# A change to a kernel

A Trainium2 kernel in Tile. Each change is traced through the code before it is run; then its result is given, and at the end why.

## The inputs

From the reference program:

~~~python
D_MODEL = 2048
BATCH = 1
SEQ = 256
DEPTH = 1
GRID_W = 64
CTX_LEN = 256
NA_HEADS = 8
NA_HEAD_DIM = 128
NA_WIDTH = NA_HEADS * NA_HEAD_DIM
NA_KH_MAX = 8
NA_KW = 16
FT_GROUPS = 4
FT_GROUP_DIM = 128
FT_WIDTH = FT_GROUPS * FT_GROUP_DIM
POOL_WINDOWS = (2, 4, 8, 16)
POOL_GROUP_DIM = 128
POOL_WIDTH = len(POOL_WINDOWS) * POOL_GROUP_DIM
SC_WIDTH = 512
SC_CONV = 3
N_BRANCH = 4
IN_WIDTH = 3 * NA_WIDTH + FT_WIDTH + POOL_WIDTH + 3 * SC_WIDTH
D_FF = 256 * math.ceil(8 * D_MODEL / (3 * 256))
N_MOD = 6
RMS_EPS = 1e-6
kernel_name = 'hybrid_natten_fnet_pool_shortconv_dit'
_drawn_inputs = setup_inputs
def setup_inputs(seed: int = 0) -> dict:
    key = jax.random.key(seed)
    ks = jax.random.split(key, 32)
    f32 = jnp.float32
    L = DEPTH
    D = D_MODEL
    def nrm(k, shape, scale):
        return jax.random.normal(k, shape, f32) * scale
    return {
        'x': nrm(ks[0], (BATCH, SEQ, D), 1.0),
        'c': nrm(ks[1], (BATCH, D), 1.0),
        'ctx': nrm(ks[2], (BATCH, CTX_LEN, D), 1.0),
        'c_ctx': nrm(ks[3], (D,), 1.0),
        'w_mod': nrm(ks[4], (L, D, N_MOD * D), D ** -0.5),
        'b_mod': nrm(ks[5], (L, N_MOD * D), 0.01),
        'norm1_w': 1.0 + nrm(ks[6], (L, D), 0.05),
        'w_in': nrm(ks[7], (L, D, IN_WIDTH), D ** -0.5),
        'q_norm_w': 1.0 + nrm(ks[8], (L, NA_HEAD_DIM), 0.05),
        'k_norm_w': 1.0 + nrm(ks[9], (L, NA_HEAD_DIM), 0.05),
        'rpb': nrm(ks[10], (L, NA_HEADS, 2 * NA_KH_MAX - 1, 2 * NA_KW - 1), 0.5),
        'w_pool': nrm(ks[11], (L, len(POOL_WINDOWS), POOL_GROUP_DIM, POOL_GROUP_DIM), POOL_GROUP_DIM ** -0.5),
        'pool_scale': 1.0 + nrm(ks[12], (L, POOL_WIDTH), 0.05),
        'conv_w': nrm(ks[13], (L, SC_CONV, SC_WIDTH), SC_CONV ** -0.5),
        'w_gate': nrm(ks[14], (L, N_BRANCH, D, D), D ** -0.5),
        'w_pa': nrm(ks[15], (L, NA_WIDTH, D), NA_WIDTH ** -0.5),
        'w_pb': nrm(ks[16], (L, FT_WIDTH, D), FT_WIDTH ** -0.5),
        'w_pc': nrm(ks[17], (L, POOL_WIDTH, D), POOL_WIDTH ** -0.5),
        'w_pd': nrm(ks[18], (L, SC_WIDTH, D), SC_WIDTH ** -0.5),
        'w_o': nrm(ks[19], (L, D, D), D ** -0.5),
        'norm2_w': 1.0 + nrm(ks[20], (L, D), 0.05),
        'w_ffn_gate': nrm(ks[21], (L, D, D_FF), D ** -0.5),
        'w_ffn_up': nrm(ks[22], (L, D, D_FF), D ** -0.5),
        'w_ffn_down': nrm(ks[23], (L, D_FF, D), D_FF ** -0.5),
    }
def setup_inputs(seed=0):
    import zlib
    import numpy as np
    out = dict(_drawn_inputs(seed))
    spreads = {}
    factors = {'ctx': 2.671,
     'b_mod': 2.836,
     'q_norm_w': 8.0,
     'k_norm_w': 8.0,
     'rpb': 5.824,
     'pool_scale': 4.224,
     'norm2_w': 2.701}
    for name, (base, spread) in spreads.items():
        noise = np.random.default_rng([zlib.crc32(name.encode()), seed]).standard_normal(out[name].shape)
        drawn = base * np.exp(spread * noise) if base else spread * noise
        out[name] = jnp.asarray(drawn.astype(out[name].dtype))
    for name, factor in factors.items():
        out[name] = (out[name] * factor).astype(out[name].dtype)
    return out
~~~

## The kernel

This version passes the check below.

~~~python
from contextlib import ExitStack, nullcontext
import concourse.bass as bass
import concourse.tile as tile
from concourse import mybir
from concourse.masks import make_identity
from concourse._compat import with_exitstack
F32 = mybir.dt.float32
F32R = mybir.dt.float32r
AF = mybir.ActivationFunctionType
ALU = mybir.AluOpType
AX = mybir.AxisListType
PSUM = bass.MemoryType.PSUM
P = 128
D = 2048
S = 256
NT = S // P
KT = D // P
INW = 5632
FF = 5632
NH = 8
GRID_W = 64
FG_LEAD = 4
LEFT = 6
WIN = 5 * 31 + GRID_W
ROWS = S // GRID_W
EPS = 1e-6
HALF = S + 2
LOAD_AT = 8
NORM2_AHEAD = 300
WO_TAIL = 8
NRAW = 5
NMRAW = 5
LAG = 3
NU = 34
CHUNKS = (1, 1, 2, 4, 4, 4)
R_C, R_CC, R_N1, R_N2, R_QN, R_KN, R_PS, R_CV, R_END = 0, 16, 32, 48, 64, 65, 66, 70, 82
@with_exitstack
def block_kernel(ctx: ExitStack, tc: tile.TileContext, t_in, out):
    nc = tc.nc
    x_d, ctx_d = t_in["x"], t_in["ctx"]
    w_mod, w_in = t_in["w_mod"], t_in["w_in"]
    const = ctx.enter_context(tc.tile_pool(name="const", bufs=1))
    up = ctx.enter_context(tc.tile_pool(name="up", bufs=1))
    wp = ctx.enter_context(tc.tile_pool(name="wp", bufs=1))
    sm = ctx.enter_context(tc.tile_pool(name="sm", bufs=1))
    psa = ctx.enter_context(tc.tile_pool(name="psa", bufs=4, space=PSUM))
    pst = ctx.enter_context(tc.tile_pool(name="pst", bufs=4, space=PSUM))
    def U(name, dtype=F32):
        return up.tile([P, 1024], dtype, tag="u", name=name, bufs=NU)
    def half(name, dtype=F32):
        return sm.tile([P, 512], dtype, tag="half", name=name, bufs=4)
    def acc_ps(name):
        return psa.tile([P, 512], F32, tag="acc", name=name)
    def tr_ps(name):
        return pst.tile([P, 512], F32, tag="tr", name=name)
    def raw_tile(name):
        return wp.tile([P, 1024], F32, tag="raw", name=name, bufs=NRAW)
    def mod_tile(name):
        return wp.tile([P, 1024], F32, tag="mraw", name=name, bufs=NMRAW)
    def split(src, name, shape, roomy=False):
        n = 1
        for s_ in shape:
            n *= s_
        assert n <= 1024
        if roomy:
            hi, lo = U(name + "h", F32R), U(name + "l", F32R)
        else:
            hi = wp.tile([P, 1024], F32R, tag="hi", name=name + "h", bufs=3)
            lo = wp.tile([P, 1024], F32R, tag="lo", name=name + "l", bufs=3)
        if len(shape) == 2:
            hv = hi[:, :n].rearrange("p (a b) -> p a b", a=shape[0])
            lv = lo[:, :n].rearrange("p (a b) -> p a b", a=shape[0])
        else:
            hv, lv = hi[:, :n], lo[:, :n]
        state["act"] = nc.scalar.copy(hv, src)
        state["dve"] = nc.vector.tensor_tensor(lv, src, hv.bitcast(F32), ALU.subtract)
        return hv, lv
    def mm3(ps, xh, xl, wh, wl, first, last):
        nc.tensor.matmul(ps, lhsT=xh, rhs=wh, start=first, stop=False)
        nc.tensor.matmul(ps, lhsT=xh, rhs=wl, start=False, stop=False)
        state["pe"] = nc.tensor.matmul(ps, lhsT=xl, rhs=wh, start=False, stop=last)
        state["pes"].append(state["pe"])
    def gemm(xT, w, row0, nk, col0, name, tail=1, inside=(), lead=1):
        pieces = []
        ps = [acc_ps(f"{name}_ps{t}") for t in range(NT)]
        for k0 in range(0, nk, 2):
            raw = raw_tile(f"{name}_w{k0}")
            rv = raw.rearrange("p (k f) -> p k f", k=2)
            r = row0 + k0 * P
            nc.sync.dma_start(
                rv, w[r:r + 2 * P, col0:col0 + 512].rearrange("(k p) f -> p k f", p=P))
            pump()
            wh, wl = split(rv, f"{name}_{k0}", (2, 512),
                           k0 + 2 * tail >= nk and tail > 1 or 6 <= k0 < 2 * lead)
            pieces += [(k0 + j, wh[:, j, :], wl[:, j, :]) for j in range(2)]
            next_step()
            if k0 == 4:
                for do in inside:
                    do()
            if k0 < 2 * lead - 2:
                continue
            if k0 == 2 * lead - 2 and lead > 1:
                tiles = [(p_, t) for t in range(NT) for p_ in pieces]
                pieces = []
            elif k0 + 2 * tail < nk:
                tiles = [(p_, t) for p_ in pieces for t in range(NT)]
                pieces = []
            elif k0 == nk - 2:
                tiles = [(p_, t) for t in range(NT) for p_ in pieces]
            else:
                continue
            for (kt, h_, l_), t in tiles:
                xh, xl = xT(kt)
                sl = slice(t * P, (t + 1) * P)
                mm3(ps[t], xh[:, sl], xl[:, sl], h_, l_, kt == 0, kt == nk - 1)
        return ps
    def tsplit(hi, lo, src):
        nc.scalar.copy(hi, src)
        nc.vector.tensor_tensor(lo, src, hi.bitcast(F32), ALU.subtract)
    steps = []
    jobs = []
    state = {"tick": 0, "hold": True, "pes": []}
    def behind(*sets):
        stack = ExitStack()
        for key in sets:
            stack.enter_context(tc.issue_after(evicted[key].ins))
        return stack
    def pin(engine):
        return tc.issue_after(state[engine].ins)
    def pump():
        state["tick"] += 3
        if state["tick"] >= 5:
            state["tick"] -= 5
            if jobs and not state["hold"]:
                jobs.pop(0)()
    def next_step():
        if steps:
            steps.pop(0)()
    packA = sm.tile([R_END, P], F32, name="packA")
    nc.sync.dma_start(packA, t_in["packA"])
    xtok = {}
    def load_tokens(which, src):
        for t in range(NT):
            for hf in range(2):
                xtok[which, t, hf] = U(f"{which}_tok{t}{hf}")
                state["load"] = nc.sync.dma_start(xtok[which, t, hf],
                                                  src[t * P:(t + 1) * P, hf * 1024:(hf + 1) * 1024])
    load_tokens("x", x_d)
    packB = sm.tile([96, P], F32, name="packB")
    nc.sync.dma_start(packB, t_in["packB"])
    ident = const.tile([P, P], F32, name="ident")
    make_identity(nc, ident)
    ones = const.tile([P, P], F32R, name="ones")
    nc.vector.tensor_scalar(ones, ident, 0.0, 1.0, ALU.mult, ALU.add)
    mhalf = const.tile([P, 1], F32, name="mhalf")
    nc.gpsimd.memset(mhalf, -0.5)
    colA = const.tile([P, R_END], F32, name="colA")
    colB = const.tile([P, 96], F32, name="colB")
    pt = tr_ps("ps_colA")
    nc.tensor.transpose(pt[:, :R_END], packA, ident[:R_END, :R_END])
    nc.vector.tensor_copy(colA, pt[:, :R_END])
    cs = const.tile([P, 2, KT], F32, name="cs")
    sg = sm.tile([P, 2 * KT], F32, name="sg")
    nc.scalar.activation(sg, colA[:, R_C:R_N1], AF.Sigmoid)
    nc.vector.tensor_tensor(cs.rearrange("p r k -> p (r k)"), sg, colA[:, R_C:R_N1], ALU.mult)
    cst = const.tile([P, KT, 32], F32, name="cst")
    nc.gpsimd.memset(cst, 0.0)
    nc.vector.tensor_copy(cst[:, :, 0:2], cs.rearrange("p r k -> p k r"))
    pt = tr_ps("ps_colB")
    nc.tensor.transpose(pt[:, :96], packB, ident[:96, :96])
    nc.vector.tensor_copy(colB, pt[:, :96])
    qks = const.tile([P, 2], F32, name="qks")
    nc.vector.tensor_scalar(qks[:, 0:1], colA[:, R_QN:R_QN + 1], float(P) ** -0.5, None, ALU.mult)
    nc.vector.tensor_copy(qks[:, 1:2], colA[:, R_KN:R_KN + 1])
    modA = const.tile([P, KT, 2], F32, name="modA")
    modB = const.tile([P, KT, 2], F32, name="modB")
    def mod1(kt0, nk):
        nf = nk * P
        box = {}
        def part(k0):
            if k0 == 0:
                box["ps"] = tr_ps(f"mod1_ps{kt0}")
            ps = box["ps"]
            kn = 4 // nk
            rvs = []
            for ka in range(k0, k0 + 4, kn):
                raw = mod_tile(f"mod1_w{kt0}_{ka}")
                nc.sync.dma_start(raw, t_in["mod1"][kt0 * KT // 4 + ka * nk // 4])
                rvs.append(raw.rearrange("p (k s f) -> p k s f", k=kn, s=2))
            for j in range(4):
                kk = k0 + j
                nc.tensor.matmul(
                    ps[32 * j:32 * j + 32, :2 * nf],
                    lhsT=cst[:, kk, :],
                    rhs=rvs[j // kn][:, j % kn, :, :].rearrange("p s f -> p (s f)"),
                    start=k0 == 0, stop=k0 == KT - 4)
        def finish():
            ps = box["ps"]
            msb = half(f"msb{kt0}")
            nc.vector.tensor_copy(msb[:, :2 * nf], ps[:, :2 * nf])
            pt_ = tr_ps(f"mod1_t{kt0}")
            for i in range(2 * nk):
                nc.tensor.transpose(pt_[:, i * P:(i + 1) * P], msb[:, i * P:(i + 1) * P], ident)
            red = sm.tile([P, 2, nk, 2], F32, tag=f"red{nk}", name=f"red{kt0}", bufs=2)
            nc.vector.tensor_reduce(
                red.rearrange("p s k r -> p (s k) r"),
                pt_[:, :2 * nf].rearrange("p (i j r) -> p i r j", j=4, r=32)[:, :, 0:2, :],
                AX.X, ALU.add)
            for s_ in range(2):
                nc.vector.tensor_tensor(
                    red[:, s_], red[:, s_],
                    colB[:, s_ * KT + kt0:s_ * KT + kt0 + nk].unsqueeze(2).to_broadcast([P, nk, 2]),
                    ALU.add)
            nc.vector.tensor_copy(modB[:, kt0:kt0 + nk, :], red[:, 0])
            nc.vector.scalar_tensor_tensor(
                modA[:, kt0:kt0 + nk, :], red[:, 1], 1.0,
                colA[:, R_N1 + kt0:R_N1 + kt0 + nk].unsqueeze(2).to_broadcast([P, nk, 2]),
                ALU.add, ALU.mult)
        return [lambda k0=k0: part(k0) for k0 in range(0, KT, 4)] + [finish]
    def rstd_of(ss, out_, n, scale):
        nc.vector.tensor_scalar(ss, ss, scale, EPS, ALU.mult, ALU.add)
        nc.gpsimd.tensor_tensor(out_, ss, mhalf.to_broadcast([P, n]), ALU.pow)
    def norm_input(which):
        ssq = sm.tile([P, NT, 2], F32, name=f"ssq_{which}")
        rs = sm.tile([P, NT], F32, name=f"rs_{which}")
        def squares(t):
            for hf in range(2):
                scr = U(f"scr_{which}{t}{hf}")
                nc.scalar.activation(scr, xtok[which, t, hf], AF.Square,
                                     accum_out=ssq[:, t, hf:hf + 1])
        def scale(t):
            ss = sm.tile([P, 1], F32, tag="ss1", name=f"ss_{which}{t}", bufs=2)
            nc.vector.tensor_tensor(ss, ssq[:, t, 0:1], ssq[:, t, 1:2], ALU.add)
            rstd_of(ss, rs[:, t:t + 1], 1, 1.0 / D)
            for hf in range(2):
                nc.vector.tensor_scalar(xtok[which, t, hf], xtok[which, t, hf], rs[:, t:t + 1],
                                        None, ALU.mult)
        return [lambda do=do, t=t: do(t) for t in range(NT) for do in (squares, scale)]
    hxh = [None] * 4
    hxl = [None] * 4
    hc = {}
    def make_h(kt, r, which):
        q, j = divmod(kt, 4)
        if r == 0:
            if hxh[q] is None:
                hxh[q] = U(f"hxh{q}", F32R).rearrange("p (k t) -> p k t", k=4)
                hxl[q] = U(f"hxl{q}", F32R).rearrange("p (k t) -> p k t", k=4)
            hi, lo = hxh[q][:, j, :], hxl[q][:, j, :]
        else:
            hi, lo = hc[kt]
        ps = tr_ps(f"h_tp{which}{kt}")
        c0 = (kt % 8) * P
        for t in range(NT):
            nc.tensor.transpose(ps[:, t * P:(t + 1) * P], xtok[which, t, kt // 8][:, c0:c0 + P], ident)
        a_, b_ = modA[:, kt, r:r + 1], modB[:, kt, r:r + 1]
        nc.scalar.activation(hi, ps[:, :S], AF.Identity, bias=b_, scale=a_)
        hf = sm.tile([P, S], F32, tag="hf", name=f"hf{which}{kt}", bufs=2)
        nc.vector.tensor_scalar(hf, ps[:, :S], a_, b_, ALU.mult, ALU.add)
        nc.vector.tensor_tensor(lo, hf, hi.bitcast(F32), ALU.subtract)
    def hx(kt):
        return hxh[kt // 4][:, kt % 4, :], hxl[kt // 4][:, kt % 4, :]
    xin = [None] * 11
    evicted = {}
    cin = [None] * 6
    def evict(ps, dst, first, g, t):
        if first:
            ins = (nc.vector.tensor_copy if (g + t) % 2 else nc.scalar.copy)(dst, ps)
            evicted.setdefault((g, t), ins)
        else:
            nc.vector.tensor_tensor(dst, dst, ps, ALU.add)
    def in_groups(kt0, nk, c0, cw):
        first = kt0 == 0
        kn, cn = min(nk, 2), 1024 // min(nk, 2)
        done = {}
        for c in range(c0, c0 + cw, cn):
            pw = min(cn, c0 + cw - c)
            for ka in range(0, nk, kn):
                raw = raw_tile(f"in_w{kt0}_{c}_{ka}")
                rv = raw[:, :kn * pw].rearrange("p (k f) -> p k f", k=kn)
                r = (kt0 + ka) * P
                with tc.issue_after(state["load"].ins) if first and c == 2048 else nullcontext():
                    nc.sync.dma_start(
                        rv, w_in[r:r + kn * P, c:c + pw].rearrange("(k p) f -> p k f", p=P))
                with behind(*{1024: ((7, 0), (7, 1)), 2048: ((9, 0), (9, 1))}.get(c, ())
                            if first else ()):
                    wh, wl = split(rv, f"in{kt0}_{c}_{ka}", (kn, pw))
                for gc in range(0, pw, 512):
                    done.setdefault(c + gc, []).append(
                        (ka, ka + kn, wh[:, :, gc:gc + 512], wl[:, :, gc:gc + 512]))
        todo = [(gc // 512, which) for gc in done
                for which in (("x", "c") if 2 <= gc // 512 < 6 else ("x",))]
        if first:
            todo.sort(key=lambda gw: gw[1] == "c")
        for g, which in todo:
            store = xin if which == "x" else cin
            if first:
                store[g] = U(f"in_{which}{g}").rearrange("p (t f) -> p t f", t=NT)
            for t in range(NT):
                next_step()
                ps = acc_ps(f"in_ps{which}{kt0}_{g}_{t}")
                sl = slice(t * P, (t + 1) * P)
                for ka, kb, wh, wl in done[g * 512]:
                    for kk in range(ka, kb):
                        hi, lo = hx(kt0 + kk) if which == "x" else hc[kt0 + kk]
                        mm3(ps, hi[:, sl], lo[:, sl], wh[:, kk - ka, :], wl[:, kk - ka, :],
                            kk == 0, kk == nk - 1)
                evict(ps, store[g][:, t, :], first, g, t)
    starts = [sum(CHUNKS[:i]) for i in range(len(CHUNKS))]
    def prep(i):
        k0, n = starts[i], CHUNKS[i]
        todo = []
        for k in range(k0, k0 + n, 2):
            todo += mod1(k, min(2, n))
        for k in range(k0, k0 + n):
            todo.append(lambda k=k: make_h(k, 0, "x"))
        def ctx_h(k):
            if (k - k0) % 4 == 0:
                ch = U(f"hch{k}", F32R).rearrange("p (k t) -> p k t", k=4)
                cl = U(f"hcl{k}", F32R).rearrange("p (k t) -> p k t", k=4)
                for kk in range(k, min(k + 4, k0 + n)):
                    hc[kk] = (ch[:, kk - k, :], cl[:, kk - k, :])
            make_h(k, 1, "c")
        for k in range(k0, k0 + n):
            todo.append(lambda k=k: ctx_h(k))
        return todo
    macc = {}
    gbc = {}
    col2 = {}
    def mod_start(m):
        macc[m] = [U(f"macc{m}_{h_}") for h_ in range(2)]
        for h_ in range(2):
            nc.gpsimd.memset(macc[m][h_], 0.0)
            c0 = m * D + h_ * 1024
            nc.gpsimd.dma_start(macc[m][h_][0:1, :], t_in["b_mod"][0:1, c0:c0 + 1024])
    mod_raw = {}
    def mod_load(m, kk, h_):
        if (kk, h_) == (0, 0):
            mod_start(m)
        raw = mod_raw[m, kk, h_] = mod_tile(f"mod{m}_{kk}{h_}")
        c0 = m * D + h_ * 1024
        nc.sync.dma_start(raw, w_mod[kk * P:(kk + 1) * P, c0:c0 + 1024])
    def mod_sum(m, kk, h_):
        with tc.issue_after(state["dve"].ins):
            nc.vector.scalar_tensor_tensor(
                macc[m][h_], mod_raw.pop((m, kk, h_)), cs[:, 0, kk:kk + 1], macc[m][h_],
                ALU.mult, ALU.add)
    def mod_bcast(m, h_):
        g = U(f"gbc{m}_{h_}")
        gh, gl = split(macc[m][h_], f"gbc{m}_{h_}", (1024,))
        for n in range(2):
            ps = tr_ps(f"gbc_ps{m}_{h_}{n}")
            sl = slice(n * 512, n * 512 + 512)
            nc.tensor.matmul(ps, lhsT=ones, rhs=gh[:, sl], start=True, stop=False)
            nc.tensor.matmul(ps, lhsT=ones, rhs=gl[:, sl], start=False, stop=True)
            nc.scalar.copy(g[:, sl], ps)
        gbc.setdefault(m, []).append(g)
    def mod_cols(m):
        c_ = const.tile([P, KT], F32, name=f"modcol{m}")
        for n in range(4):
            ps = tr_ps(f"mc_ps{m}_{n}")
            for i in range(4):
                o_ = (n % 2) * 512 + i * P
                nc.tensor.transpose(ps[:, i * P:(i + 1) * P], macc[m][n // 2][:, o_:o_ + P], ident)
            nc.vector.tensor_reduce(c_[:, n * 4:n * 4 + 4], ps.rearrange("p (i j) -> p i j", i=4),
                                    AX.X, ALU.add)
        col2[m] = c_
    def bcasts(m):
        return [lambda: mod_bcast(m, 0), lambda: mod_bcast(m, 1)]
    mod_end = {2: bcasts(2), 3: [lambda: mod_cols(3)], 4: [lambda: mod_cols(4)], 5: bcasts(5)}
    units = [(m, kk, h_) for m in mod_end for kk in range(KT) for h_ in range(2)]
    def mod_job(i):
        if i >= LAG:
            mod_sum(*units[i - LAG])
        if i < len(units):
            mod_load(*units[i])
    for i in range(len(units) + LAG):
        jobs.append(lambda i=i: mod_job(i))
        if i >= LAG and units[i - LAG][1:] == (KT - 1, 1):
            jobs += mod_end[units[i - LAG][0]]
    bT = {}
    def bt_tiles(i, n):
        for _ in range(n):
            q = len(bT.setdefault(i, []))
            bT[i].append((U(f"bTh{i}_{q}", F32R).rearrange("p (k t) -> p k t", k=4),
                          U(f"bTl{i}_{q}", F32R).rearrange("p (k t) -> p k t", k=4)))
    def bx(i):
        return lambda kt: (bT[i][kt // 4][0][:, kt % 4, :], bT[i][kt // 4][1][:, kt % 4, :])
    def qk_norm(get, name):
        box = {}
        def squares():
            scr = box["scr"] = U(f"sq_{name}")
            with pin("act"):
                nc.scalar.activation(scr, get().rearrange("p t f -> p (t f)"), AF.Square)
        def factors():
            ss = sm.tile([P, 8], F32, tag="ssh", name=f"ssh_{name}", bufs=3)
            box["rs"] = rs = sm.tile([P, 8], F32, tag="rsh", name=f"rsh_{name}", bufs=3)
            with pin("dve"):
                nc.vector.tensor_reduce(ss, box["scr"].rearrange("p (h d) -> p h d", d=P), AX.X, ALU.add)
                rstd_of(ss, rs, 8, 1.0 / P)
        def scale():
            v3 = get().rearrange("p t (h d) -> p (t h) d", d=P)
            with pin("dve"):
                nc.vector.tensor_tensor(v3, v3, box["rs"].unsqueeze(2).to_broadcast([P, 8, P]), ALU.mult)
        return squares, factors, scale
    rpb = t_in["rpb"]
    wmask = const.tile([P, GRID_W], F32, name="wmask")
    nc.gpsimd.dma_start(wmask, t_in["wmask"])
    biases = {}
    def window_load(h0):
        w_ = sm.tile([P, 2, WIN], F32, tag="window", name=f"window{h0}", bufs=1)
        for hf in range(2):
            src = bass.AP(rpb.tensor, rpb.offset + h0 * 15 * 31 + (5 - hf) * 31 - 48,
                          [[1, GRID_W], [15 * 31, 2], [1, WIN]])
            nc.gpsimd.dma_start(w_[hf * GRID_W:(hf + 1) * GRID_W], src)
        return w_
    def bias_of(b, w_, i):
        for t in range(NT):
            v = w_[:, i, (1 - t) * 62:(1 - t) * 62 + GRID_W]
            v = bass.AP(v.tensor, v.offset, [v.ap[0], [31, ROWS], [1, GRID_W]])
            nc.gpsimd.tensor_tensor(b[:, i, t, :].rearrange("p (a c) -> p a c", a=ROWS), v,
                                    wmask.unsqueeze(1).to_broadcast([P, ROWS, GRID_W]), ALU.add)
        return b[:, i]
    windows = {}
    def bias_load(h0):
        windows[h0] = window_load(h0)
    def bias_mask(h0):
        b = U(f"bias{h0}").rearrange("p (h t f) -> p h t f", h=2, t=NT)
        for i in range(2):
            biases[h0 + i] = bias_of(b, windows[h0], i)
    def reverse(v):
        return v.rearrange("p (r c) -> p r c", c=GRID_W)[:, :, ::-1]
    def head(h):
        g, o_ = h // 4, (h % 4) * P
        box = {}
        sls = [slice(t * P, (t + 1) * P) for t in range(NT)]
        def operands():
            qf = box["qf"] = U(f"qf{h}")
            pa, pb = tr_ps(f"qk_ps{h}"), tr_ps(f"ck_ps{h}")
            with pin("pe"):
                for t in range(NT):
                    nc.tensor.transpose(pa[:, t * P:(t + 1) * P], xin[g][:, t, o_:o_ + P], ident)
                    nc.tensor.transpose(pa[:, S + t * P:S + (t + 1) * P], xin[2 + g][:, t, o_:o_ + P], ident)
                    nc.tensor.transpose(pb[:, t * P:(t + 1) * P], cin[2 + g][:, t, o_:o_ + P], ident)
            with pin("act"):
                nc.scalar.mul(qf[:, 0:S].rearrange("p (r c) -> p r c", c=GRID_W), reverse(pa[:, 0:S]), qks[:, 0:1])
                nc.scalar.mul(qf[:, 2 * S:3 * S], pb[:, :S], qks[:, 1:2])
            with pin("dve"):
                nc.vector.tensor_scalar(qf[:, S:2 * S], pa[:, S:2 * S], qks[:, 1:2], None, ALU.mult)
        def scores():
            qf = box["qf"]
            box["p"] = p_ = U(f"p{h}").rearrange("p (t f) -> p t f", t=NT)
            box["sum"] = sm.tile([P, NT], F32, tag="sum", name=f"sum{h}", bufs=2)
            s_ps = [tr_ps(f"s_ps{h}{t}") for t in range(NT)]
            with pin("pe"):
                for t in range(NT):
                    nc.tensor.matmul(s_ps[t], lhsT=qf[:, sls[t]], rhs=qf[:, S:3 * S], start=True, stop=True)
            for t in range(NT):
                nmx = sm.tile([P, 1], F32, tag="nmx", name=f"nmx{h}{t}", bufs=2)
                with pin("dve"):
                    nc.vector.tensor_tensor(s_ps[t][:, :S], s_ps[t][:, :S], biases[h][:, t, :], ALU.add)
                    nc.vector.tensor_reduce(nmx, s_ps[t], AX.X, ALU.max, negate=True)
                with pin("act"):
                    nc.scalar.activation(p_[:, t, :], s_ps[t], AF.Exp, bias=nmx, scale=1.0,
                                         accum_out=box["sum"][:, t:t + 1])
        def normalise():
            rc = sm.tile([P, NT], F32, tag="rc", name=f"rc{h}", bufs=2)
            with pin("dve"):
                nc.vector.reciprocal(rc, box["sum"])
                for t in range(NT):
                    nc.vector.tensor_scalar(box["p"][:, t, :], box["p"][:, t, :], rc[:, t:t + 1], None, ALU.mult)
        def turn():
            box["pT"] = U(f"pT{h}").rearrange("p (j q) -> p j q", j=4)
            for t in range(NT):
                p_ps = tr_ps(f"p_ps{h}{t}")
                with pin("pe"):
                    for j in range(4):
                        nc.tensor.transpose(p_ps[:, j * P:(j + 1) * P], box["p"][:, t, j * P:(j + 1) * P], ident)
                with pin("act"):
                    nc.scalar.copy(box["pT"][:, :, sls[t]], p_ps.rearrange("p (j q) -> p j q", j=4))
        def values():
            o_ps = tr_ps(f"o_ps{h}")
            with pin("pe"):
                for j in range(4):
                    v_ = xin[4 + g] if j < 2 else cin[4 + g]
                    nc.tensor.matmul(o_ps[:, :S], lhsT=v_[:, j % 2, o_:o_ + P], rhs=box["pT"][:, j, :],
                                     start=j == 0, stop=j == 3)
            if h % 4 == 0:
                bt_tiles(0, 1)
            hi, lo = bT[0][h // 4]
            tsplit(hi[:, h % 4, :].rearrange("p (r c) -> p r c", c=GRID_W),
                   lo[:, h % 4, :].rearrange("p (r c) -> p r c", c=GRID_W), reverse(o_ps[:, :S]))
        return operands, scores, normalise, turn, values
    tables = {}
    def load_tables():
        dl = mod_tile("dft_l")[:, :2 * HALF].rearrange("p (t f) -> p t f", t=2)
        nc.sync.dma_start(dl, t_in["dft_l"].rearrange("(t p) f -> p t f", p=P))
        small = mod_tile("dft_d")
        dd = small[:, :2 * P].rearrange("p (s f) -> p s f", s=2)
        nc.sync.dma_start(dd, t_in["dft_d"].rearrange("s p f -> p s f"))
        wpool = small[:, 512:].rearrange("p (g f) -> p g f", g=4)
        nc.sync.dma_start(wpool, t_in["w_pool"].rearrange("g p f -> p g f"))
        tables.update(dl=dl, dd=dd, wpool=wpool)
    def skewed(one, two, n):
        def both(i):
            with pin("pe"):
                if i < n:
                    one(i)
                if i > 1:
                    two(i - 2)
        return [lambda i=i: both(i) for i in range(n + 2)]
    def fourier():
        a_ = {}
        def tokens(g):
            ps = tr_ps(f"ft_ps{g}")
            for t in range(NT):
                nc.tensor.matmul(ps[:, :HALF], lhsT=xin[6][:, t, g * P:(g + 1) * P],
                                 rhs=tables["dl"][:, t, :], start=t == 0, stop=t == NT - 1)
            a_[g] = half(f"ft_a{g}")
            h_ = HALF // 2
            nc.scalar.copy(a_[g].rearrange("p (s k) -> p s k", s=2)[:, :, :h_],
                           ps[:, :HALF].rearrange("p (s k) -> p s k", s=2))
            nc.vector.tensor_copy(a_[g][:, h_:S], ps[:, 1:h_ - 1][:, ::-1])
            nc.vector.tensor_scalar(a_[g][:, S + h_:], ps[:, h_ + 1:HALF - 1][:, ::-1], -1.0, None, ALU.mult)
        def features(g):
            if g == 0:
                bt_tiles(1, 1)
            po = tr_ps(f"ft_o{g}")
            for s_ in range(2):
                nc.tensor.matmul(po[:, :S], lhsT=tables["dd"][:, s_, :], rhs=a_[g][:, s_ * S:(s_ + 1) * S],
                                 start=s_ == 0, stop=s_ == 1)
            tsplit(bT[1][0][0][:, g, :], bT[1][0][1][:, g, :], po[:, :S])
            if g == 3:
                load_pool()
        return skewed(tokens, features, 4)
    def load_pool():
        am = tables["pool_m"] = []
        for g in range(4):
            am.append(half(f"pool_m{g}").rearrange("p (t f) -> p t f", t=2))
            nc.sync.dma_start(am[g], t_in["pool_m"][g].rearrange("(t p) f -> p t f", p=P))
    def pooling():
        a_ = {}
        def tokens(g):
            ps = tr_ps(f"pool_ps{g}")
            for t in range(NT):
                nc.tensor.matmul(ps[:, :S], lhsT=xin[7][:, t, g * P:(g + 1) * P],
                                 rhs=tables["pool_m"][g][:, t, :], start=t == 0, stop=t == NT - 1)
            a_[g] = U(f"pool_a{g}")
            nc.scalar.copy(a_[g][:, :S], ps[:, :S])
        def features(g):
            if g == 0:
                bt_tiles(2, 1)
            po = tr_ps(f"pool_o{g}")
            nc.tensor.matmul(po[:, :S], lhsT=tables["wpool"][:, g, :], rhs=a_[g][:, :S], start=True, stop=True)
            y_ = a_[g][:, 512:]
            nc.vector.tensor_scalar(y_[:, :S], po[:, :S], colA[:, R_PS + g:R_PS + g + 1], None, ALU.mult)
            tsplit(bT[2][0][0][:, g, :], bT[2][0][1][:, g, :], y_[:, :S])
        return skewed(tokens, features, 4)
    def conv_gate():
        nc.gpsimd.tensor_tensor(xin[10], xin[10], xin[8], ALU.mult)
    def short_conv():
        box = {}
        def tokens(b):
            if b == 0:
                bt_tiles(3, 1)
            ps = tr_ps(f"cv_ps{b}")
            for t in range(NT):
                nc.tensor.transpose(ps[:, t * P:(t + 1) * P], xin[10][:, t, b * P:(b + 1) * P], ident)
                nc.tensor.transpose(ps[:, S + t * P:S + (t + 1) * P], xin[9][:, t, b * P:(b + 1) * P], ident)
            cv = U(f"cv{b}")
            up_ = cv[:, :S + 2]
            nc.gpsimd.memset(up_[:, 0:1], 0.0)
            nc.gpsimd.memset(up_[:, S + 1:S + 2], 0.0)
            nc.scalar.copy(up_[:, 1:S + 1], ps[:, :S])
            box[b] = cv, ps
        def features(b):
            cv, ps = box[b]
            up_, y_ = cv[:, :S + 2], cv[:, 512:]
            w_ = [colA[:, R_CV + 4 * i + b:R_CV + 4 * i + b + 1] for i in range(3)]
            with pin("dve"):
                nc.vector.tensor_scalar(y_[:, :S], up_[:, 0:S], w_[0], None, ALU.mult)
                nc.vector.scalar_tensor_tensor(y_[:, :S], up_[:, 1:S + 1], w_[1], y_[:, :S], ALU.mult, ALU.add)
                nc.vector.scalar_tensor_tensor(y_[:, :S], up_[:, 2:S + 2], w_[2], y_[:, :S], ALU.mult, ALU.add)
                nc.vector.tensor_tensor(y_[:, :S], y_[:, :S], ps[:, S:], ALU.mult)
            tsplit(bT[3][0][0][:, b, :], bT[3][0][1][:, b, :], y_[:, :S])
        return skewed(tokens, features, 4)
    w_branch = (t_in["w_pa"], t_in["w_pb"], t_in["w_pc"], t_in["w_pd"])
    yT = []
    ytok = {}
    made = set()
    def made_by(i, todo):
        return todo + [lambda: made.add(i)]
    def gate(n, i, first):
        if first:
            ytok[n] = U(f"y{n}").rearrange("p (t f) -> p t f", t=NT)
        y = ytok[n]
        ps = gemm(hx, t_in["w_gate"][i], 0, KT, n * 512, f"gt{i}_{n}")
        sgt = U(f"sg{i}_{n}").rearrange("p (t f) -> p t f", t=NT)
        for t in range(NT):
            nc.scalar.activation(sgt[:, t, :], ps[t], AF.Sigmoid)
        while i not in made:
            next_step()
        br = gemm(bx(i), w_branch[i], 0, 8 if i == 0 else 4, n * 512, f"br{i}_{n}")
        for t in range(NT):
            if first:
                nc.vector.tensor_tensor(y[:, t, :], sgt[:, t, :], br[t], ALU.mult)
            else:
                nc.vector.tensor_tensor(sgt[:, t, :], sgt[:, t, :], br[t], ALU.mult)
                nc.vector.tensor_tensor(y[:, t, :], y[:, t, :], sgt[:, t, :], ALU.add)
    def merge(n):
        y = ytok[n]
        yh = U(f"yh{n}", F32R).rearrange("p (k t) -> p k t", k=4)
        yl = U(f"yl{n}", F32R).rearrange("p (k t) -> p k t", k=4)
        for pr in range(2):
            ps = tr_ps(f"y_tp{n}{pr}")
            for j in range(2):
                for t in range(NT):
                    b = pr * 2 + j
                    nc.tensor.transpose(ps[:, (j * 2 + t) * P:(j * 2 + t + 1) * P],
                                        y[:, t, b * P:(b + 1) * P], ident)
            tsplit(yh[:, 2 * pr:2 * pr + 2, :], yl[:, 2 * pr:2 * pr + 2, :],
                   ps.rearrange("p (k t) -> p k t", k=2))
        yT.append((yh, yl))
    def nop():
        pass
    for step in mod1(0, 1):
        step()
    for step in norm_input("x"):
        step()
    first = prep(0)[5:]
    first.pop(0)()
    in_groups(0, 1, 0, 1024)
    load_tokens("c", ctx_d)
    todo = prep(1)
    in_groups(0, 1, 3072, 1024)
    def tied(do, *sets):
        def step():
            with behind(*sets):
                do()
        return step
    sq0, nm0, sq1, nm1 = norm_input("c")
    tied(sq0, (7, 1))()
    steps += [nop, nop, tied(sq1, (8, 0)), nop, tied(nm0, (9, 0)), nop]
    in_groups(0, 1, 4096, 1536)
    def context():
        with pin("pe"):
            first.pop(0)()
    steps += [todo[0], todo[1], tied(nm1, (10, 1)), todo[2], nop, nop, context] + todo[3:]
    in_groups(0, 1, 1024, 2048)
    while steps:
        next_step()
    for i in range(1, len(CHUNKS) - 1):
        nk = CHUNKS[i]
        cols = 2048 // nk
        tiles = [(c, min(cols, INW - c)) for c in range(0, INW, cols)]
        todo = prep(i + 1)
        per = -(-len(todo) // len(tiles))
        for c, w_ in tiles:
            in_groups(starts[i], nk, c, w_)
            for _ in range(per):
                if todo:
                    todo.pop(0)()
        while todo:
            todo.pop(0)()
    def last(g):
        in_groups(starts[-1], CHUNKS[-1], g * 512, 512)
    last(0)
    last(2)
    Op, Sc, No, Tu, Va = zip(*[head(h) for h in range(NH)])
    Sq, Fa, Mu = zip(*[qk_norm(lambda st=st, g=g: st[g], n_) for n_, st, g in (
        ("q0", xin, 0), ("k0", xin, 2), ("c0", cin, 2), ("q1", xin, 1), ("k1", xin, 3), ("c1", cin, 3))])
    Bi, Ma = [[lambda f=f, h=h: f(h) for h in (0, 2, 4, 6)] for f in (bias_load, bias_mask)]
    steps += [Bi[0], Sq[0], Sq[1], Fa[0], Sq[2], Fa[1], Mu[0], Fa[2], Mu[1], Mu[2]]
    last(4)
    last(1)
    last(3)
    steps += [Ma[0], Op[0], Bi[1], Sc[0], Sq[3], No[0], Op[1], Tu[0], Sc[1], Va[0], No[1], Fa[3], Tu[1], Ma[1]]
    for g in (5, 6, 7, 8, 9, 10):
        last(g)
        if g == LOAD_AT:
            load_tables()
    steps += made_by(1, fourier()) + [Va[1], Op[2], Mu[3], Sc[2]]
    gate(0, 1, True)
    steps += made_by(2, pooling()) + [No[2], Sq[4], Tu[2], conv_gate, Op[3]]
    gate(0, 2, False)
    state["hold"] = False
    steps += made_by(3, short_conv())
    steps += [Sc[3], Va[2], Fa[4], No[3], Sq[5], Tu[3]]
    gate(0, 3, False)
    steps += [Bi[2], Mu[4], Fa[5], Va[3], Mu[5], Ma[2], Op[4], Bi[3], Sc[4], Op[5], No[4], Sc[5], Tu[4],
              No[5], Va[4], Ma[3], Op[6], Tu[5], Sc[6], Va[5], No[6], Op[7], Tu[6], Sc[7], Va[6], No[7], nop,
              Tu[7], nop]
    steps += made_by(0, [Va[7]])
    for i in (1, 2, 3):
        gate(1, i, i == 1)
    for n in range(2):
        gate(n, 0, False)
        merge(n)
    for n in range(2, 4):
        for idx, i in enumerate((1, 2, 3, 0)):
            gate(n, i, idx == 0)
        merge(n)
    xres = []
    for n in range(4):
        xr = U(f"xres{n}").rearrange("p (t f) -> p t f", t=NT)
        nc.gpsimd.dma_start(xr, x_d[:, n * 512:(n + 1) * 512].rearrange("(t p) f -> p t f", p=P))
        xres.append(xr)
    ssq = sm.tile([P, NT, 4], F32, name="ssq2")
    ss2 = sm.tile([P, NT], F32, name="ss2")
    rs2 = sm.tile([P, NT], F32, name="rs2")
    wo_last = []
    def residual(n, t, ps, gsl, tmps):
        tmp = tmps[:, t * 512:(t + 1) * 512]
        nc.vector.tensor_tensor(tmp, ps, gsl, ALU.mult)
        added = nc.vector.tensor_tensor(xres[n][:, t, :], xres[n][:, t, :], tmp, ALU.add)
        nc.scalar.activation(tmp, xres[n][:, t, :], AF.Square, accum_out=ssq[:, t, n:n + 1])
        return added
    wo_later = []
    for n in range(4):
        while n == 2 and 4 not in col2:
            jobs.pop(0)()
        state["hold"] = n > 1
        ps = gemm(lambda kt: (yT[kt // 4][0][:, kt % 4, :], yT[kt // 4][1][:, kt % 4, :]),
                  t_in["w_o"], 0, KT, n * 512, f"wo{n}", tail=WO_TAIL if n == 3 else 1,
                  inside=wo_later)
        wo_later = []
        gsl = gbc[2][n // 2][:, (n % 2) * 512:(n % 2) * 512 + 512]
        tmps = U(f"tmp{n}")
        for t in range(NT):
            if n == 3:
                wo_last.append((ps[t], gsl, tmps))
                continue
            wo_later.append(lambda a=(n, t, ps[t], gsl, tmps): residual(*a))
    a2 = const.tile([P, KT], F32, name="a2")
    nc.vector.scalar_tensor_tensor(a2, col2[4], 1.0, colA[:, R_N2:R_N2 + KT], ALU.add, ALU.mult)
    h2 = [(U(f"h2h{q}", F32R).rearrange("p (k t) -> p k t", k=4),
           U(f"h2l{q}", F32R).rearrange("p (k t) -> p k t", k=4)) for q in range(4)]
    def norm2(t):
        added = residual(3, t, *wo_last[t])
        nc.vector.tensor_reduce(ss2[:, t:t + 1], ssq[:, t, :], AX.X, ALU.add)
        rstd_of(ss2[:, t:t + 1], rs2[:, t:t + 1], 1, 1.0 / D)
        sl = slice(t * P, (t + 1) * P)
        xns = []
        for q in range(4):
            xn = U(f"xn2_{q}{t}")
            xns.append(xn)
            if q % 2 == 0:
                nc.scalar.activation(xn[:, :512], xres[q][:, t, :], AF.Copy, scale=rs2[:, t:t + 1])
            else:
                nc.vector.tensor_scalar(xn[:, :512], xres[q][:, t, :], rs2[:, t:t + 1], None, ALU.mult)
        for q in range(4):
            xn, hf = xns[q][:, :512], xns[q][:, 512:]
            ps = tr_ps(f"h2_tp{q}{t}")
            with tc.issue_after(wo_pe.ins) if t == 0 else nullcontext():
                for b in range(4):
                    nc.tensor.transpose(ps[:, b * P:(b + 1) * P], xn[:, b * P:(b + 1) * P], ident)
            for b in range(4):
                kt = q * 4 + b
                bs = slice(b * P, (b + 1) * P)
                if b % 2 == 0:
                    nc.vector.tensor_scalar(hf[:, bs], ps[:, bs], a2[:, kt:kt + 1],
                                            col2[3][:, kt:kt + 1], ALU.mult, ALU.add)
                else:
                    nc.scalar.activation(hf[:, bs], ps[:, bs], AF.Identity, scale=a2[:, kt:kt + 1],
                                         bias=col2[3][:, kt:kt + 1])
            tsplit(h2[q][0][:, :, sl], h2[q][1][:, :, sl], hf.rearrange("p (k t) -> p k t", k=4))
        return added
    wo_pe = state["pes"][-LEFT - 1]
    with tc.high_priority(offset=NORM2_AHEAD):
        added = norm2(0)
    norm2(1)
    def h2x(kt):
        return h2[kt // 4][0][:, kt % 4, :], h2[kt // 4][1][:, kt % 4, :]
    mT = []
    for n in range(FF // 512):
        with tc.issue_after(added.ins) if n == 0 else nullcontext():
            pg = gemm(h2x, t_in["w_ffn_gate"], 0, KT, n * 512, f"fg{n}", lead=FG_LEAD if n == 0 else 1)
        m = U(f"mid{n}").rearrange("p (t f) -> p t f", t=NT)
        for t in range(NT):
            nc.scalar.activation(m[:, t, :], pg[t], AF.Silu)
        state["hold"] = False
        pu = gemm(h2x, t_in["w_ffn_up"], 0, KT, n * 512, f"fu{n}")
        for t in range(NT):
            nc.vector.tensor_tensor(m[:, t, :], m[:, t, :], pu[t], ALU.mult)
        mh = U(f"mh{n}", F32R).rearrange("p (k t) -> p k t", k=4)
        ml = U(f"ml{n}", F32R).rearrange("p (k t) -> p k t", k=4)
        for pr in range(2):
            ps = tr_ps(f"m_tp{n}{pr}")
            for j in range(2):
                for t in range(NT):
                    b = pr * 2 + j
                    nc.tensor.transpose(ps[:, (j * 2 + t) * P:(j * 2 + t + 1) * P],
                                        m[:, t, b * P:(b + 1) * P], ident)
            tsplit(mh[:, 2 * pr:2 * pr + 2, :], ml[:, 2 * pr:2 * pr + 2, :],
                   ps.rearrange("p (k t) -> p k t", k=2))
        mT.append((mh, ml))
    while jobs:
        jobs.pop(0)()
    for n in range(4):
        ps = gemm(lambda kt: (mT[kt // 4][0][:, kt % 4, :], mT[kt // 4][1][:, kt % 4, :]),
                  t_in["w_ffn_down"], 0, FF // P, n * 512, f"dn{n}")
        gsl = gbc[5][n // 2][:, (n % 2) * 512:(n % 2) * 512 + 512]
        for t in range(NT):
            tmp = half(f"tmpo{n}{t}")
            nc.vector.tensor_tensor(tmp, ps[t], gsl, ALU.mult)
            nc.vector.tensor_tensor(tmp, tmp, xres[n][:, t, :], ALU.add)
            nc.scalar.dma_start(out[t * P:(t + 1) * P, n * 512:(n + 1) * 512], tmp)
def _constants():
    import numpy as np
    m = np.arange(S)
    ang = 2.0 * np.pi * ((m[:, None] * m[None, :]) % S) / S
    dft_l = np.concatenate([np.cos(ang)[:, :HALF // 2], np.sin(ang)[:, :HALF // 2]], axis=1).astype(np.float32)
    m = np.arange(P)
    ang = 2.0 * np.pi * ((m[:, None] * m[None, :]) % P) / P
    norm = 1.0 / np.sqrt(float(S * P))
    dft_d = np.stack([np.cos(ang) * norm, -np.sin(ang) * norm]).astype(np.float32)
    pos = np.arange(S)
    pool = []
    for w in (2, 4, 8, 16):
        lo = np.clip(pos - w // 2, 0, S)
        hi = np.clip(pos - w // 2 + w, 0, S)
        a = (pos[:, None] >= lo[None, :]) & (pos[:, None] < hi[None, :])
        pool.append(a / (hi - lo)[None, :].astype(np.float64) - np.eye(S))
    pool = np.stack(pool).astype(np.float32)
    cols = np.arange(GRID_W)
    start = np.clip(cols - 8, 0, GRID_W - 16)
    inside = (cols[None, :] >= start[:, None]) & (cols[None, :] < start[:, None] + 16)
    wmask = np.where(inside, 0.0, -1e30).astype(np.float32)[::-1]
    wmask = np.concatenate([wmask, wmask], axis=0)
    return {"dft_l": dft_l, "dft_d": dft_d, "pool_m": pool, "wmask": wmask}
def kernel(**inputs):
    import numpy as np
    import concourse.bacc as bacc
    from concourse.bass_utils import run_bass_kernel_spmd
    a = {k: np.asarray(v) for k, v in inputs.items()}
    rows = [a["c"], a["c_ctx"], a["norm1_w"], a["norm2_w"], a["q_norm_w"], a["k_norm_w"],
            a["pool_scale"], a["conv_w"]]
    arrays = {
        "x": a["x"].reshape(S, D), "ctx": a["ctx"].reshape(S, D),
        "w_mod": a["w_mod"].reshape(D, 6 * D), "b_mod": a["b_mod"].reshape(1, 6 * D),
        "w_in": a["w_in"].reshape(D, INW), "rpb": a["rpb"].reshape(NH, 15, 31),
        "w_pool": a["w_pool"].reshape(4, P, P),
        "w_gate": a["w_gate"].reshape(4, D, D),
        "w_pa": a["w_pa"].reshape(1024, D), "w_pb": a["w_pb"].reshape(512, D),
        "w_pc": a["w_pc"].reshape(512, D), "w_pd": a["w_pd"].reshape(512, D),
        "w_o": a["w_o"].reshape(D, D), "w_ffn_gate": a["w_ffn_gate"].reshape(D, FF),
        "w_ffn_up": a["w_ffn_up"].reshape(D, FF), "w_ffn_down": a["w_ffn_down"].reshape(FF, D),
        "packA": np.concatenate([r.reshape(-1, P) for r in rows], axis=0),
        "packB": a["b_mod"].reshape(96, P),
    }
    mod1 = []
    w1 = a["w_mod"].reshape(D, 6 * D)[:, :2 * D].reshape(KT, P, 2, D)
    for k0, nk in zip([sum(CHUNKS[:i]) for i in range(len(CHUNKS))], CHUNKS):
        for k in range(k0, k0 + nk, 2):
            n, f = 4 // min(2, nk), min(2, nk) * P
            w_ = w1[:, :, :, k * P:k * P + f].reshape(KT // n, n, P, 2, f)
            mod1.append(w_.transpose(0, 2, 1, 3, 4).reshape(KT // n, P, 1024))
    arrays["mod1"] = np.concatenate(mod1, axis=0)
    arrays.update(_constants())
    nc = bacc.Bacc("TRN2", target_bir_lowering=False, num_devices=1,
                   dynamic_dma_scratch_size=4096)
    feed, t_in = {}, {}
    for name, v in arrays.items():
        v = np.ascontiguousarray(v)
        feed[f"in_{name}"] = v
        t_in[name] = nc.dram_tensor(f"in_{name}", v.shape, mybir.dt.from_np(v.dtype),
                                    kind="ExternalInput").ap()
    out = nc.dram_tensor("out_0", (S, D), F32, kind="ExternalOutput").ap()
    with tile.TileContext(nc) as tc:
        block_kernel(tc, t_in, out)
    r = run_bass_kernel_spmd(nc, [feed], core_ids=[0])
    return np.asarray(r.results[0]["out_0"]).reshape(1, S, D)
~~~

## The check

Each version is built for the chip and then run in the instruction-level simulator with its race detector on. The run must end, and the outputs must be finite and agree with the reference within bounds. A version can fail by a data race, a semaphore race, a deadlock, NaN or inf, wrong values, a read of memory that it has not written, or a refusal by the build. The simulator fills memory that was never written with NaN and refuses most reads of bytes that still belong to an earlier tile. Tile gives a tile its slot at its first write; tiles of one tag take their slots in the order in which the code first writes them, while other ready work may be reordered; a deadlock over slots is found when the kernel is built.

## Change 1, to the kernel above

~~~diff
--- before.py
+++ after.py
@@ -223,19 +223,20 @@
     def norm_input(which):
         ssq = sm.tile([P, NT, 2], F32, name=f"ssq_{which}")
         rs = sm.tile([P, NT], F32, name=f"rs_{which}")
-        def squares(t):
-            for hf in range(2):
-                scr = U(f"scr_{which}{t}{hf}")
-                nc.scalar.activation(scr, xtok[which, t, hf], AF.Square,
-                                     accum_out=ssq[:, t, hf:hf + 1])
-        def scale(t):
+        def squares(t, hf):
+            scr = U(f"scr_{which}{t}{hf}")
+            nc.scalar.activation(scr, xtok[which, t, hf], AF.Square,
+                                 accum_out=ssq[:, t, hf:hf + 1])
+        def scale(t, hf):
+            if hf == 1:
+                return
             ss = sm.tile([P, 1], F32, tag="ss1", name=f"ss_{which}{t}", bufs=2)
             nc.vector.tensor_tensor(ss, ssq[:, t, 0:1], ssq[:, t, 1:2], ALU.add)
             rstd_of(ss, rs[:, t:t + 1], 1, 1.0 / D)
             for hf in range(2):
                 nc.vector.tensor_scalar(xtok[which, t, hf], xtok[which, t, hf], rs[:, t:t + 1],
                                         None, ALU.mult)
-        return [lambda do=do, t=t: do(t) for t in range(NT) for do in (squares, scale)]
+        return [[lambda do=do, t=t, hf=hf: do(t, hf) for t in range(NT) for hf in range(2)] for do in (squares, scale)]
     hxh = [None] * 4
     hxl = [None] * 4
     hc = {}
@@ -268,7 +269,7 @@
             evicted.setdefault((g, t), ins)
         else:
             nc.vector.tensor_tensor(dst, dst, ps, ALU.add)
-    def in_groups(kt0, nk, c0, cw):
+    def halves(kt0, nk, c0, cw):
         first = kt0 == 0
         kn, cn = min(nk, 2), 1024 // min(nk, 2)
         done = {}
@@ -281,12 +282,14 @@
                 with tc.issue_after(state["load"].ins) if first and c == 2048 else nullcontext():
                     nc.sync.dma_start(
                         rv, w_in[r:r + kn * P, c:c + pw].rearrange("(k p) f -> p k f", p=P))
-                with behind(*{1024: ((7, 0), (7, 1)), 2048: ((9, 0), (9, 1))}.get(c, ())
-                            if first else ()):
-                    wh, wl = split(rv, f"in{kt0}_{c}_{ka}", (kn, pw))
+                wh, wl = split(rv, f"in{kt0}_{c}_{ka}", (kn, pw))
                 for gc in range(0, pw, 512):
                     done.setdefault(c + gc, []).append(
                         (ka, ka + kn, wh[:, :, gc:gc + 512], wl[:, :, gc:gc + 512]))
+        return done
+    def in_groups(kt0, nk, c0=0, cw=0, done=None):
+        first = kt0 == 0
+        done = done or halves(kt0, nk, c0, cw)
         todo = [(gc // 512, which) for gc in done
                 for which in (("x", "c") if 2 <= gc // 512 < 6 else ("x",))]
         if first:
@@ -624,7 +627,7 @@
         pass
     for step in mod1(0, 1):
         step()
-    for step in norm_input("x"):
+    for step in sum(zip(*norm_input("x")), ()):
         step()
     first = prep(0)[5:]
     first.pop(0)()
@@ -637,15 +640,24 @@
             with behind(*sets):
                 do()
         return step
-    sq0, nm0, sq1, nm1 = norm_input("c")
-    tied(sq0, (7, 1))()
-    steps += [nop, nop, tied(sq1, (8, 0)), nop, tied(nm0, (9, 0)), nop]
-    in_groups(0, 1, 4096, 1536)
+    sq, nm = norm_input("c")
+    now = halves(0, 1, 4096, 1536)
+    with behind((7, 0), (7, 1)):
+        later = halves(0, 1, 1024, 1024)
+    with pin("act"):
+        sq[0]()
+    def last_piece():
+        with behind((9, 0), (9, 1)):
+            later.update(halves(0, 1, 2048, 1024))
+    steps += [nop, tied(sq[1], (8, 0)), nop, nop, tied(sq[2], (9, 1)), last_piece]
+    in_groups(0, 1, done=now)
     def context():
         with pin("pe"):
             first.pop(0)()
-    steps += [todo[0], todo[1], tied(nm1, (10, 1)), todo[2], nop, nop, context] + todo[3:]
-    in_groups(0, 1, 1024, 2048)
+    tied(sq[3], (10, 0))()
+    steps += [todo[0], lambda: tied(nm[0], (10, 1))(), todo[1], lambda: tied(nm[2], (2, 1))(), todo[2], nop, context]
+    steps += todo[3:]
+    in_groups(0, 1, done=later)
     while steps:
         next_step()
     for i in range(1, len(CHUNKS) - 1):
~~~

### Trace

1. The hunks in diff order:
- `norm_input`: `squares` and `scale` now take `(t, hf)`. `scale` returns when `hf == 1`. The return value becomes two lists of four lambdas. Touches `ssq`, `rs`, `xtok`, tags "u" and "ss1".
- `in_groups` is split. `halves` holds the loads and `split` calls (tags "raw", "hi", "lo"). The built-in `behind` on columns 1024 and 2048 goes.
- `in_groups` takes `done`, with default column arguments.
- The x caller becomes `for step in sum(zip(*norm_input("x")), ())`.
- The context schedule is rewritten with `now`, `later`, `last_piece`, `sq[...]` and `nm[...]`.

2. The lists that `norm_input` returns. The outer comprehension runs over `do in (squares, scale)`, the inner over `t` and `hf`. The first list is squares(0,0), squares(0,1), squares(1,0), squares(1,1). The second is scale with the same four pairs. All three values are bound as lambda defaults, so there is no late binding. The loop `for hf in range(2)` inside `scale` rebinds a local after the test, which is harmless.

3. The x caller, run by hand. `zip(*...)` pairs entry i of the first list with entry i of the second, and `sum(..., ())` flattens the pairs:
- trip 1: squares(0,0), then scale(0,0)
- trip 2: squares(0,1), then scale(0,1)
- trip 3: squares(1,0), then scale(1,0)
- trip 4: squares(1,1), then scale(1,1)
The question is which of the two scale calls per `t` does the work. `if hf == 1: return` makes scale(0,1) and scale(1,1) empty, so the work is in scale(0,0) and scale(1,0).

4. The bytes that scale(0,0) reads. Its first instruction is `nc.vector.tensor_tensor(ss, ssq[:, t, 0:1], ssq[:, t, 1:2], ALU.add)` with t = 0. Writers traced before it: squares(0,0), with `accum_out=ssq[:, 0, 0:1]`. The column `ssq[:, 0, 1:2]` is written only by squares(0,1), which is traced one entry later. Does anything else fill it, such as a memset or an earlier tile? `ssq` is a fresh `sm` tile named `ssq_x` with its own name as tag, and no line clears it. Could the scheduler move squares(0,1) ahead and so hide the fault? Dependencies follow traced order: the add reads the column and squares(0,1) writes it later, so this is a write after a read and the write waits for the read. The read meets bytes that were never written.

5. The consequence of that read. `rstd_of` turns `ss` into `rs[:, 0:1]` through the multiply, the add and the GpSimd `pow`. Then both `xtok["x", 0, 0]` and `xtok["x", 0, 1]` are multiplied by it. With the never-written bytes held as NaN, the whole first token tile is lost. squares(0,1) then squares an already scaled tile, too late to help. scale(1,0) repeats the fault with `ssq[:, 1, 1:2]`. The old flattening ran squares(t) over both halves before scale(t), so each add had both columns.

6. The context side, for the same ordering. `sq, nm = norm_input("c")` unpacks the two lists. sq[0] is traced after `later`; sq[1] and sq[2] are steps in `in_groups(0, 1, done=now)`; sq[3] follows that call. nm[0] and nm[2] are steps in the next call, so all four columns of `ssq_c` are written before nm[0]. Omitting nm[1] and nm[3] costs nothing, since they return at once. This side closes.

7. Names looked up in `evicted`. For `now` the groups are 8, 9 and 10, six t-trips, one step popped before each: nop at (8,0), sq[1] at (8,1) needing (8,0), nop at (9,0), nop at (9,1), sq[2] at (10,0) needing (9,1), and `last_piece` at (10,1) needing (9,0) and (9,1). Every key exists when used. `tied(sq[3], (10, 0))` comes after the call, and (10+0)%2 is 0, so that eviction is on ScalarE, the engine of the square. For `later`, nm[0] at (2,1) uses (10,1) and nm[2] at (3,1) uses (2,1). Both are VectorE evictions that already exist. `context` comes at (5,0), after both scales and before the first "c" group.

8. Slots of "hi" and "lo", three each. Call the pieces H1 (0), H2 (3072), H3 (4096), H4 (5120), H5 (1024), H6 (2048). H4 takes the slot of H1, freed by groups 0 and 1. H5 takes that of H2, freed by groups 6 and 7. H6 takes that of H3, freed by groups 8 and 9, whose last matmuls are traced before `last_piece`. No piece waits on work that depends on it. "raw" has five slots and these pieces use six in order, the sixth waiting for the split of the first. No cycle appears.

9. The dictionary merge. `later` starts with keys 1024 and 1536; the update adds 2048 and 2560 before `in_groups(0, 1, done=later)` builds its list of groups 2 to 5. Other callers pass four positional arguments and still reach `halves`. The context loads already carry `state["load"]`, so c = 2048 finds its edge target.

10. Legality of engines and shapes is unaltered: the same instructions on the same tiles. The Trainium skill page "ScalarE: Activation LUTs" gives an ACTIVATE one accumulator output, and each call here still names one column, so no call fills the neighbouring column.

11. Weighing. The rewritten context schedule holds in slots, keys and order. The x path fails on every schedule, since the dependency itself pins the add before the writer of `ssq[:, 0, 1:2]`. It lies in the opening part of the kernel, ahead of all GEMM work. The forecast is a read of never-written memory; NaN spreading from it is the same fault seen a step later, and ranks second.

Verdict before the run: it reads memory that it has not written, or goes out of bounds (chance of passing: 3 in 100).

### Result

The version read memory that it had not written, or went out of bounds.

~~~text
RuntimeError: Attempt to read data for sbuf tensor ssq_x_152 (id: 30) accessed memory that's uninitialized
~~~

## Why change 1 failed

Another version passed the same check. Against the failing version:

~~~diff
--- before.py
+++ after.py
@@ -228,7 +228,7 @@
             nc.scalar.activation(scr, xtok[which, t, hf], AF.Square,
                                  accum_out=ssq[:, t, hf:hf + 1])
         def scale(t, hf):
-            if hf == 1:
+            if hf == 0:
                 return
             ss = sm.tile([P, 1], F32, tag="ss1", name=f"ss_{which}{t}", bufs=2)
             nc.vector.tensor_tensor(ss, ssq[:, t, 0:1], ssq[:, t, 1:2], ALU.add)
@@ -655,7 +655,7 @@
         with pin("pe"):
             first.pop(0)()
     tied(sq[3], (10, 0))()
-    steps += [todo[0], lambda: tied(nm[0], (10, 1))(), todo[1], lambda: tied(nm[2], (2, 1))(), todo[2], nop, context]
+    steps += [todo[0], lambda: tied(nm[1], (10, 1))(), todo[1], lambda: tied(nm[3], (2, 1))(), todo[2], nop, context]
     steps += todo[3:]
     in_groups(0, 1, done=later)
     while steps:
~~~

`sum(zip(*norm_input("x")), ())` pairs squares(0,0) with scale(0,0), then squares(0,1) with scale(0,1). Under `if hf == 1: return` the working call is scale(0,0). Its first instruction adds `ssq[:, t, 0:1]` and `ssq[:, t, 1:2]`, and at t = 0 only the first column has been written, by the `accum_out` of squares(0,0). The second is written by squares(0,1), traced one entry later, and no line clears `ssq`. Tile keeps traced dependencies, so that write stays behind the read. The message names `ssq_x_152`; it does not print the column or the instruction, but this is the first read of that tile.

`if hf == 0: return` moves the work to scale(t, 1), after both squares of t, which cures the order. For the context, the change to nm[1] and nm[3] is its necessary companion: nm[0] and nm[2] would now return at once and leave the context tokens unscaled. The context order was sound in the failing version too.

A chip would be harmed (not run): by the code, the add would take whatever bytes the column held, and the reciprocal root built from it scales both halves of that token tile. The rule, that a read must follow its writer, comes from the message and the stated check; the order comes from the code.

The trace in hindsight. Steps 3 and 4 decided it: the zip order, then the column `ssq[:, 0, 1:2]` whose writer is traced one entry after the add. The message names that tile. Recounted and found right: four pairs, six trips over groups 8, 9 and 10, six pieces over three "hi" slots and five "raw" slots, and the eviction keys of step 7. One phrase of step 11 is too wide: the x normalisation comes ahead of `in_groups` and `gemm`, but not of all matrix work, since `mod1(0, 1)` with its sixteen matmuls is traced before it; the verdict does not rest on this. Step 5 follows NaN onward, but the simulator stopped at the read itself, as step 11 ranked it. The doubts on the context schedule, steps 6 to 9, are settled by the passing version, which keeps that schedule and alters only which `nm` entries do the work.

To carry over. When a loop body is cut into per-half calls and the lists are interleaved with `zip`, check that the call that combines the halves is traced after the last half is written, separately for each caller that orders the lists.
